# A change to a kernel

A Trainium2 kernel in raw Bass. Each change is traced through the code before it is run; then its result is given, and at the end why.

## The inputs

From the reference program:

~~~python
D_MODEL = 2048
BATCH = 1
SEQ = 256
DEPTH = 1
MIX_WIDTH = D_MODEL
DN_WIDTH = MIX_WIDTH // 2
DN_HEAD_DIM = 128
DN_HEADS = DN_WIDTH // DN_HEAD_DIM
POOL_WIDTH = MIX_WIDTH - DN_WIDTH
POOL_WINDOWS = (2, 4, 8, 16)
POOL_GROUPS = len(POOL_WINDOWS)
POOL_GROUP_DIM = POOL_WIDTH // POOL_GROUPS
SHORT_CONV = 4
CHUNK = 64
D_FF = 5632
FFN_CONV = 3
EPS = 1e-6
IN_WIDTH = 4 * DN_WIDTH + 2 * DN_HEADS + POOL_WIDTH
kernel_name = "hybrid_gdn_pool_convffn"
_drawn_inputs = setup_inputs
def setup_inputs(seed: int = 0) -> dict:
    key = jax.random.key(seed)
    ks = jax.random.split(key, 17)
    nrm = lambda k, shape, s: jax.random.normal(k, shape, dtype=jnp.float32) * s
    L = DEPTH
    dt = jnp.exp(jax.random.uniform(ks[5], (L, DN_HEADS), minval=math.log(1e-3), maxval=math.log(0.1)))
    return {
        "x": nrm(ks[0], (BATCH, SEQ, D_MODEL), 1.0),
        "norm1_w": 1.0 + nrm(ks[1], (L, D_MODEL), 0.02),
        "w_in": nrm(ks[2], (L, D_MODEL, IN_WIDTH), D_MODEL ** -0.5),
        "conv_qkv_w": nrm(ks[3], (L, SHORT_CONV, 3 * DN_WIDTH), SHORT_CONV ** -0.5),
        "a_log": jnp.log(jax.random.uniform(ks[4], (L, DN_HEADS), minval=1.0, maxval=16.0)),
        "dt_bias": dt + jnp.log(-jnp.expm1(-dt)),
        "out_norm_w": 1.0 + nrm(ks[6], (L, DN_HEAD_DIM), 0.02),
        "pool_w": nrm(ks[7], (L, POOL_GROUPS, POOL_GROUP_DIM, POOL_GROUP_DIM), POOL_GROUP_DIM ** -0.5),
        "pool_scale": 1.0 + nrm(ks[8], (L, POOL_WIDTH), 0.02),
        "w_out": nrm(ks[9], (L, MIX_WIDTH, D_MODEL), MIX_WIDTH ** -0.5),
        "norm2_w": 1.0 + nrm(ks[10], (L, D_MODEL), 0.02),
        "w_up": nrm(ks[11], (L, D_MODEL, 2 * D_FF), D_MODEL ** -0.5),
        "conv_ffn_w": nrm(ks[12], (L, FFN_CONV, 2 * D_FF), FFN_CONV ** -0.5),
        "conv_ffn_b": nrm(ks[13], (L, 2 * D_FF), 0.01),
        "w_down": nrm(ks[14], (L, D_FF, D_MODEL), D_FF ** -0.5),
        "final_norm_w": 1.0 + nrm(ks[15], (D_MODEL,), 0.02),
    }
def setup_inputs(seed=0):
    import zlib
    import numpy as np
    out = dict(_drawn_inputs(seed))
    spreads = {}
    factors = {'norm1_w': 3.317,
     'out_norm_w': 24.589,
     'pool_scale': 20.493,
     'norm2_w': 13.902,
     'conv_ffn_b': 27.463,
     'final_norm_w': 7.525}
    for name, (base, spread) in spreads.items():
        noise = np.random.default_rng([zlib.crc32(name.encode()), seed]).standard_normal(out[name].shape)
        drawn = base * np.exp(spread * noise) if base else spread * noise
        out[name] = __import__('jax').numpy.asarray(drawn.astype(out[name].dtype))
    for name, factor in factors.items():
        out[name] = (out[name] * factor).astype(out[name].dtype)
    return out
~~~

## The kernel

This version passes the check below. Parts that the changes do not touch are left out, as marked.

~~~python
from contextlib import ExitStack
import concourse.bass as bass
from concourse import mybir
F32 = mybir.dt.float32
F32R = mybir.dt.float32r
ALU = mybir.AluOpType
ACT = mybir.ActivationFunctionType
P = 128
EPS = 1e-6
PAD = 3
LEVELS = (2, 4, 8, 16, 32)
WINDOWS = (2, 4, 8, 16)
# ... lines 13 to 18 left out
C_COUNT = C_HALF + 2 * P
C_IDENT = C_COUNT + 64
C_ONES = C_IDENT + P
# ... lines 22 to 42 left out
def hybrid_layer(nc, x, norm1_w, w_in, conv_qkv_w, a_log, dt_bias, out_norm_w, pool_w, pool_scale,
                 w_out, norm2_w, w_up, conv_ffn_w, conv_ffn_b, w_down, final_norm_w, table, out):
    SEQ, D = x.shape[1], x.shape[2]
    HEADS = a_log.shape[1]
    DN = HEADS * P
    FF = w_down.shape[1]
    KD = D // P
    KF = FF // P
    TT = SEQ // P
# ... lines 52 to 55 left out
    OUT_B, UP_B, DOWN_B = 10, 14, 36
    DOWN_U, DOWN_T = 4 * DOWN_B, 4 * DOWN_B
    DOWN_STEPS = KF // 4
    PASSES = KD // 4
    IN_COLS = [512 * i for i in range(6)] + [4 * DN + 2 * HEADS + 512 * i for i in range(2)] \
        + [3 * DN + 512 * i for i in range(2)]
    w_in2, w_out2, w_up2, w_down2 = w_in[0], w_out[0], w_up[0], w_down[0]
    x2, out2 = x[0], out[0]
    ctx = ExitStack()
    phase_a = ExitStack()
    with ctx:
        def sb(name, shape, dt=F32, where=ctx):
            return where.enter_context(nc.sbuf_tensor(name, shape, dt))
        def sem(name):
            return ctx.enter_context(nc.semaphore(name))
        ps = ctx.enter_context(nc.psum_tensor("ps", [P, 8, 512], F32))
# ... lines 72 to 75 left out
        xT = sb("xT", [P, KD, SEQ])
        cols = sb("cols", [P, 505])
        ident = sb("ident", [P, P])
        ones = sb("ones", [P, P])
        yb = sb("yb", [P, 4, SEQ])
# ... lines 81 to 85 left out
        cst = sb("cst", [P, C_IDENT], F32, phase_a)
        qkv = sb("qkv", [P, 3, HEADS, SEQ], F32, phase_a)
# ... lines 88 to 94 left out
        gates = sb("gates", [P, 16 * 14 + 16], F32, phase_a)
# ... lines 96 to 99 left out
        xtok = scr[:, 0:2, :]
        h32 = scr[:, 0:2, :].rearrange("p a (t n) -> p (a t) n", n=SEQ)
        staged = scr[:, 2, 0:768].rearrange("p (i n) -> p i n", n=P)
        w_log = scr[:, 2, 1024:1280].rearrange("p (k n) -> p k n", n=16)
# ... lines 104 to 108 left out
        sq_q, sq_k = scr[:, 3, :], scr[:, 2, :]
# ... lines 110 to 113 left out
        S = dt_s[:, :].rearrange("p (h n) -> p h n", n=P)
# ... lines 115 to 123 left out
        rdiag = scr[:, 3, 1024:1280].rearrange("p (a n) -> p a n", n=P)
# ... lines 125 to 128 left out
        g_in, g_beta, g_g = gates[:, 0:32], gcol(2), gcol(3)
        g_t1, g_t2, g_sum, g_eg, g_kt, g_nbeg = gcol(4), gcol(5), gcol(6, 64), gcol(10), gcol(11), gcol(12)
        g_cum, g_tot = g_sum[:, 0:16], g_sum[:, 16:32]
# ... lines 132 to 136 left out
        N1, N2, NF, PSC, ONW, CB, CW, QW = 0, 16, 32, 48, 56, 57, 145, 409
# ... lines 138 to 150 left out
        raw_loaded = [sem("raw_loaded0"), sem("raw_loaded1")]
        hi_split, lo_split = sem("hi_split"), sem("lo_split")
        slabs = sem("slabs")
        copied = sem("copied")
        evacuated = sem("evacuated")
        tapped = sem("tapped")
        tap1, tap2 = sem("tap1"), sem("tap2")
        convolved = sem("convolved")
        silu_done = sem("silu_done")
        product = sem("product")
        product_hi, product_lo = sem("product_hi"), sem("product_lo")
        residual = sem("residual")
        squared, summed = sem("squared"), sem("summed")
# ... lines 164 to 170 stand in the diff
        filled = sem("filled")
        zeroed = sem("zeroed")
        logits, logits_copied, logits_twice, logits_turned = sem("logits"), sem("logits_copied"), sem("logits_twice"), sem("logits_turned")
        gate_chain, minus_abs, gate_exp, gate_log, log_decay = sem("gate_chain"), sem("minus_abs"), sem("gate_exp"), sem("gate_log"), sem("log_decay")
        decay_sums, decay_summed, decay_exps, gates_ready = sem("decay_sums"), sem("decay_summed"), sem("decay_exps"), sem("gates_ready")
        diag_ready = sem("diag_ready")
        qk_sq, qk_sum, qk_root, qk_inv, norm_cols = (sem(n) for n in ("qk_sq", "qk_sum", "qk_root", "qk_inv", "norm_cols"))
        decay_rows, decay_diff, decay_bound, decay_exp, decay_ready, beta_decay, q_row, q_decay = (
            sem(n) for n in ("decay_rows", "decay_diff", "decay_bound", "decay_exp", "decay_ready", "beta_decay", "q_row", "q_decay"))
        kq, lt_ready, qkt_ready, qg_rows, qg_ready = (sem(n) for n in ("kq", "lt_ready", "qkt_ready", "qg_rows", "qg_ready"))
        tt_part, tt_first, t_turned, t_first = sem("tt_part"), sem("tt_first"), sem("t_turned"), sem("t_first")
        l_masked, lx, lx_copied, tlt, t_joined, t_back, tt_copied = (
            sem(n) for n in ("l_masked", "lx", "lx_copied", "tlt", "t_joined", "t_back", "tt_copied"))
        k_tok, k_scaled, v_tok, v_scaled, w_prod, w_copied = (
            sem(n) for n in ("k_tok", "k_scaled", "v_tok", "v_scaled", "w_prod", "w_copied"))
        v_prod, v_copied, so_prod, s_ready, o_copied = (sem(n) for n in ("v_prod", "v_copied", "so_prod", "s_ready", "o_copied"))
        o_sq, o_sum, o_root, o_inv, o_diag, o_row, o_normed, o_gated, o_hi, o_lo = (
            sem(n) for n in ("o_sq", "o_sum", "o_root", "o_inv", "o_diag", "o_row", "o_normed", "o_gated", "o_hi", "o_lo"))
        pool_chain, pooled, pool_prod, pool_out, pool_hi, pool_lo = (
            sem(n) for n in ("pool_chain", "pooled", "pool_prod", "pool_out", "pool_hi", "pool_lo"))
        scaled = sem("scaled")
        y_weighted, y_turned, stored = sem("y_weighted"), sem("y_turned"), sem("stored")
        y_kept = [sem("y_kept_act"), sem("y_kept_dve")]
        y_scaled = [sem("y_scaled_act"), sem("y_scaled_dve")]
        def halves(t, slot, h, k=4):
            n = 1024 // k
            return t[:, slot, :].rearrange("p (k n) -> p k n", k=k)[:, :, n * h:n * h + n]
        SCHEDULE = {4: ("decay_rows", 0), 7: ("q_row", 0), 9: ("kq", 0), 12: ("qg_rows", 0), 13: ("first", 0)}
        for l in range(len(LEVELS)):
# ... lines 200 to 208 stand in the diff
            return 4 if d % 2 == 0 else 0
        def y_piece(g, t):
            return xT[:, 4 * g + 2 * t:4 * g + 2 * t + 2, :].rearrange("p a n -> p (a n)")
        PIECES = [(0, 1, 1), (0, 0, 0), (1, 0, 1), (1, 1, 1), (2, 0, 0), (2, 1, 1), (3, 0, 0), (3, 1, 1)]
        block = ctx.enter_context(nc.Block())
# ... lines 214 to 220 stand in the diff
                sp.dma_start(raw[:, slot, :].rearrange("p (k n) -> p k n", k=k),
                             src.rearrange("(k p) n -> p k n", p=P)).then_inc(raw_loaded[slot], 16)
            def load_block(b, w, c0, order=(0, 1, 2, 3), first=False):
                for i, r in enumerate(order):
                    load(4 * b + i, i % 2, w[512 * r:512 * r + 512, bass.ds(c0, 512)], 4, first and i < 2)
            load_block(0, w_in2, IN_COLS[0], first=True)
            with sp.Fori(1, 6) as i:
                load_block(i, w_in2, i * 512)
            for b in range(6, 10):
                load_block(b, w_in2, IN_COLS[b])
# ... lines 231 to 235 left out
            for d in range(PASSES):
                u, c = DOWN_U + DOWN_STEPS * d, slice(512 * d, 512 * d + 512)
                load(u, u % 2, w_down2[0:512, c], 4)
                with sp.Fori(0, DOWN_STEPS // 2) as i:
# ... lines 240 to 242 left out
            for g, t, e in PIECES:
                done[e] += 1
                sp.wait_ge(y_scaled[e], done[e])
                sp.dma_start(out2[P * t:P * t + P, 512 * g:512 * g + 512], y_piece(g, t)).then_inc(stored, 16)
            sp.wait_ge(stored, 16 * 8)
        @block.gpsimd
        def _(pool):
# ... lines 250 to 256 stand in the diff
            pool.memset(LT, 0.0).then_inc(zeroed, 1)
            pool.wait_ge(decay_summed, 1)
            pool.tensor_tensor(diag_g, times(cst[:, C_EYE2:C_EYE2 + 64], J), over(g_cum, 64), ALU.mult).then_inc(diag_ready, 1)
            pool.wait_ge(norm_cols, 1)
            pool.wait_ge(qk_sum, 1)
            pool.tensor_tensor(diag_b, times(cst[:, C_EYE2:C_EYE2 + 64], J), over(g_brk, 64), ALU.mult).then_inc(diag_ready, 1)
            pool.tensor_tensor(qkt[:, :, :], times(cst[:, C_CAUSAL:C_CAUSAL + 64], J), over(g_rk, 64), ALU.mult).then_inc(diag_ready, 1)
            pool.wait_ge(norm_cols, 2)
            pool.tensor_tensor(diag_q, times(cst[:, C_EYE2:C_EYE2 + 64], J), over(g_qs, 64), ALU.mult).then_inc(diag_ready, 1)
            pool.wait_ge(norm_cols, 3)
            pool.tensor_tensor(diag_eq, times(cst[:, C_EYE2:C_EYE2 + 64], J), over(g_eq, 64), ALU.mult).then_inc(diag_ready, 1)
            pool.wait_ge(qg_rows, PAIRS)
            for l in range(len(LEVELS)):
                for p in range(PAIRS):
# ... lines 271 to 274 left out
                    pool.tensor_tensor(masked[:, js(p), :], LT[:, js(p), :], times(cst[:, C_NM + P * l:C_NM + P * l + P], CHUNKS),
                                       ALU.mult).then_inc(l_masked, 1)
            n = 0
            pool.wait_ge(lx, PAIRS * len(LEVELS))
            for g, w in enumerate(WINDOWS):
# ... lines 280 to 292 left out
                pool.tensor_scalar(mean[:, :, 16:], src[:, :, 16:], 1.0 / w, None, ALU.mult).then_inc(pool_chain, 1)
# ... lines 294 to 298 left out
            with pool.Fori(0, DOWN_B - UP_B) as i:
                for f in range(4):
                    pool.wait_ge(evacuated, 4 * i + 4 * UP_B + f + 1)
                    pool.tensor_tensor(ub[:, f, PAD:], ub[:, f, PAD:], rstd[:, :], ALU.mult).then_inc(scaled, 1)
        @block.scalar
        def _(act_e):
# ... lines 305 to 322 stand in the diff
                    a.wait_ge(raw_loaded[slot], 16 * (use + 1))
                if not (isinstance(u, int) and u < 2):
                    a.wait_ge(slabs, 4 * (u - 2) + 2 * (h + 1))
                copy(halves(w_hi, slot, h, k), halves(raw, slot, h, k)).then_inc(hi_split, 1)
# ... lines 327 to 338 stand in the diff
                    a.activation(yb[:, f, :], ub[:, f, PAD:], ACT.Identity, scale=cols[:, bass.ds(weight + f, 1)],
                                 bias=0.0 if bias is None else cols[:, bass.ds(bias + f, 1)]).then_inc(tapped, 1)
            def post_square(t, n):
                for f in range(4):
                    a.wait_ge(residual, n + f + 1)
                    a.activation(yb[:, f, :], xT[:, bass.ds(t + f, 1), :].rearrange("p a n -> p (a n)"), ACT.Square).then_inc(squared, 1)
# ... lines 345 to 375 stand in the diff
                a.activation(g_t2, g_t2, ACT.Exp).then_inc(gate_exp, 1)
                a.wait_ge(gate_exp, 3)
                a.activation(g_t2, g_t2, ACT.Ln, bias=1.0).then_inc(gate_log, 1)
# ... lines 379 to 384 stand in the diff
                hi(i, 1)
# ... lines 386 to 409 stand in the diff
                for p in range(PAIRS):
                    n = PAIRS * k + p
                    if step == "decay_rows":
                        a.wait_ge(decay_bound, p + 1)
                        a.activation(decay[:, js(p), :], decay[:, js(p), :], ACT.Exp).then_inc(decay_exp, 1)
                    elif step == "first":
# ... lines 416 to 437 left out
                    elif step == "mixer":
                        for f in range(2):
                            a.wait_ge(pool_prod, p + 1)
                            a.activation(uT[:, 2 * p + f, :], ps[:, 4 + p, SEQ * f:SEQ * f + SEQ], ACT.Identity,
                                         scale=cols[:, PSC + 2 * p + f:PSC + 2 * p + f + 1]).then_inc(pool_out, 1)
                if step == "outputs" and k == CHUNKS - 1:
                    for p in range(PAIRS):
                        a.wait_ge(o_copied, PAIRS * k + p + 1)
                        a.activation(sq_o[:, hs(p), :], oT[:, hs(p), :], ACT.Square).then_inc(o_sq, 1)
# ... lines 447 to 452 left out
                    a.wait_ge(slabs, 4 * 36 + 4 * (k + 1))
                    copy(act[:, 4 * k:4 * k + 4, 0:SEQ], uT[:, 4 * k:4 * k + 4, :]).then_inc(pool_hi, 1)
            def z_silu(n):
# ... lines 456 to 465 stand in the diff
                qkv_silu(10 + f // 2, f)
            for q in range(QUARTERS):
                if q in (16, 32, 48):
                    post_copy(20 + q // 4, 92 + q)
                if q in SCHEDULE:
                    act_step(*SCHEDULE[q])
                if q % 2:
                    late_half(q // 2 + 2)
# ... lines 474 to 519 left out
            def act_up_block(b, i, prev, first=False):
                hi(b, 0)
                if prev is not None:
                    free = (product_lo, 4 * i - 3) if prev == "gate" and not first else None
# ... lines 524 to 546 left out
            def hi_down(d, n, i=0):
                u = DOWN_U + DOWN_STEPS * d + n
                for h in range(2):
                    hi_half(u + 2 * i, u // 2 + i, u % 2, h)
            for d in range(PASSES):
                t = 4 * (d - 1)
                hi_down(d, 0)
                if d == 0:
                    post_copy(4 * DOWN_B - 4, 16 * DOWN_B - 4)
                else:
                    post_copy(DOWN_T + t, 4 * (DOWN_U + DOWN_STEPS * d) - 4, (product_lo, 41) if d == 1 else (summed, 16 + t - 3),
                              bank=pass_bank(d - 1))
                hi_down(d, 1)
                if d == 0:
                    post_tap(scaled, 84, CW + 176 + 84, CB + 84)
                else:
                    post_square(t, 16 + t)
                hi_down(d, 2)
                with a.Fori(0, 3) as i:
                    hi_down(d, 3, i)
# ... lines 567 to 579 stand in the diff
            for g, t, e in PIECES:
                if e == 0:
                    a.wait_ge(y_kept[t] if g < 3 else y_turned, g + 1 if g < 3 else 8)
                    a.activation(y_piece(g, t), y_piece(g, t) if g < 3 else ps[:, pass_bank(3) + t, :], ACT.Copy,
                                 scale=y_rstd[:, t:t + 1]).then_inc(y_scaled[0], 1)
        @block.vector
        def _(v):
            def lo_half(u2, slot, h, k=4):
                v.wait_ge(hi_split, u2 + 1)
                v.tensor_tensor(halves(w_lo, slot, h, k), halves(raw, slot, h, k),
                                halves(w_hi, slot, h, k).bitcast(F32), ALU.subtract).then_inc(lo_split, 1)
# ... lines 591 to 598 stand in the diff
                    v.tensor_tensor(ub[:, f, PAD:], ps[:, bank + f, 0:256], yb[:, f, :], ALU.add).then_inc(evacuated, 1)
            def tap(f, back, weight, done, n):
                v.scalar_tensor_tensor(out=yb[:, f, :], in0=ub[:, f, PAD - back:PAD - back + SEQ],
                                       scalar=cols[:, bass.ds(weight + f, 1)], in1=yb[:, f, :],
                                       op0=ALU.mult, op1=ALU.add).then_inc(done, 1)
            def conv_qkv(t):
                for f in range(4):
                    v.wait_ge(tapped, t + f + 1)
                    tap(f, 1, QW + 48 + t, tap1, t)
                for f in range(4):
                    v.wait_ge(tap1, t + f + 1)
                    tap(f, 2, QW + 24 + t, tap2, t)
                for f in range(4):
                    v.wait_ge(tap2, t + f + 1)
                    tap(f, 3, QW + t, convolved, t)
            def conv_ffn(n, t):
                for f in range(4):
                    v.wait_ge(tapped, 24 + n + f + 1)
                    tap(f, 1, CW + 88 + t, tap1, t)
# ... lines 618 to 630 stand in the diff
                    else:
                        v.wait_ge(summed, n + f)
                        v.tensor_tensor(sumsq[:, :], sumsq[:, :], yb[:, f, :], ALU.add).then_inc(summed, 1)
            def split_lo(group, g, n):
# ... lines 635 to 683 stand in the diff
                link(v.scalar_tensor_tensor(out=g_t3, in0=y, scalar=0.0, in1=g_t2, op0=ALU.max, op1=ALU.add))
                for h in range(2):
                    ea = al8[HALF[h]].rearrange("p (j h) -> p h j", h=2)[:, h]
                    sp_h = g_t3[HALF[h]].rearrange("p (j c) -> p j c", c=CHUNKS)
                    last = v.scalar_tensor_tensor(out=g_g[HALF[h]].rearrange("p (j c) -> p j c", c=CHUNKS), in0=sp_h, scalar=-1.0,
                                                  in1=over(ea, CHUNKS), op0=ALU.mult, op1=ALU.mult)
                last.then_inc(log_decay, 1)
# ... lines 691 to 712 stand in the diff
            v.tensor_tensor(g_brk, g_beta, g_rk, ALU.mult).then_inc(norm_cols, 1)
            v.tensor_scalar(g_qs, g_rq, QSCALE, None, ALU.mult).then_inc(norm_cols, 1)
            v.wait_ge(norm_cols, 2)
            v.wait_ge(decay_exps, 3)
            v.tensor_tensor(g_eq, g_eg, g_qs, ALU.mult).then_inc(norm_cols, 1)
            v.scalar_tensor_tensor(out=g_nbeg, in0=g_brk, scalar=-1.0, in1=g_eg, op0=ALU.mult, op1=ALU.mult)
            v.tensor_tensor(g_kt, g_kt, g_rk, ALU.mult).then_inc(gates_ready, 1)
            def dve_step(step, k):
                if step == "decay_rows":
                    for p in range(PAIRS):
                        v.wait_ge(decay_rows, p + 1)
                        v.tensor_tensor(decay[:, js(p), :], ps[:, 4 + p, 0:SEQ].rearrange("p (j n) -> p j n", n=64),
                                        over(g_cum[:, js(p)], 64), ALU.subtract).then_inc(decay_diff, 1)
# ... lines 726 to 729 left out
                    for p in range(PAIRS):
                        v.wait_ge(decay_exp, p + 1)
                        v.tensor_tensor(decay[:, js(p), :], decay[:, js(p), :], qkt[:, js(p), :], ALU.mult).then_inc(decay_ready, 1)
                    for p in range(PAIRS):
                        v.wait_ge(decay_ready, p + 1)
                        v.tensor_tensor(bdec[:, js(p), :], ps[:, 4 + p, SEQ:].rearrange("p (j n) -> p j n", n=64),
                                        decay[:, js(p), :], ALU.mult).then_inc(beta_decay, 1)
# ... lines 737 to 799 left out
                if step == "o_sums":
# ... lines 801 to 803 left out
                    for p in range(PAIRS):
                        v.tensor_tensor(diag_o[:, 4 * p:4 * p + 4, :], times(ident[:, :], 4), over(g_ro[:, 4 * p:4 * p + 4], P),
                                        ALU.mult).then_inc(o_diag, 1)
                if step == "o_rows":
                    for p in range(PAIRS):
                        v.wait_ge(o_row, p + 1)
                        v.tensor_tensor(oT[:, hs(p), :], oT[:, hs(p), :], pbank(p, SEQ), ALU.mult).then_inc(o_normed, 1)
                    gate_heads(0)
            def gate_heads(g):
                v.wait_ge(silu_done, 28 + 4 * g)
                for p in (2 * g, 2 * g + 1):
# ... lines 815 to 824 stand in the diff
                    for f in range(4):
                        t = 20 + q // 4 + f
                        v.wait_ge(copied, t + 1)
                        v.tensor_tensor(uT[:, t - 24, :], ps[:, f, 0:256], yb[:, f, :], ALU.add).then_inc(evacuated, 1)
                if q == 48:
                    post_add(32)
                if q in SCHEDULE:
                    dve_step(*SCHEDULE[q])
                if q % 2:
                    late_half(q // 2 + 2)
# ... lines 835 to 911 left out
            def lo_down(d, n, i=0):
                u = DOWN_U + DOWN_STEPS * d + n
                for h in range(2):
                    lo_half(2 * u + h + 4 * i, u % 2, h)
            def post_weight(g):
                for t in range(4 * g, 4 * g + 4):
                    v.wait_ge(squared, 16 + t + 1)
                    v.tensor_scalar(xT[:, t, :], xT[:, t, :], cols[:, NF + t:NF + t + 1], None, ALU.mult).then_inc(y_weighted, 1)
            for d in range(PASSES):
# ... lines 921 to 930 left out
                else:
                    post_residual(t, 16 + t, DOWN_T + t)
                lo_down(d, 2)
                if d:
                    post_sum(16 + t, d == 1)
                    post_weight(d - 1)
                with v.Fori(0, 3) as i:
                    lo_down(d, 3, i)
# ... lines 939 to 952 stand in the diff
            v.wait_ge(rstd_ready, 2)
            for g, t, e in PIECES:
                if e == 1:
                    v.wait_ge(y_kept[t] if g < 3 else y_turned, g + 1 if g < 3 else 8)
                    v.tensor_scalar(y_piece(g, t), y_piece(g, t) if g < 3 else ps[:, pass_bank(3) + t, :], y_rstd[:, t:t + 1], None,
                                    ALU.mult).then_inc(y_scaled[1], 1)
        @block.tensor
        def _(t_e):
            t = t_e
            def slab(slot, f, k, x, start, stop, bank):
# ... lines 963 to 965 left out
                for n in range(k):
                    c = slice(P * f, P * f + P)
                    t.matmul(ps[:, bank, :], wh[:, n, c], x[n], start=start and n == 0, stop=False)
                    last = t.matmul(ps[:, bank, 0:SEQ], wl[:, n, c], x[n][:, 0:SEQ], start=False, stop=stop and n == k - 1)
                return last
            def quarter(b, i, f):
# ... lines 972 to 974 left out
                    t.wait_ge(evacuated, 4 * b + f - 3)
                slab(i % 2, f, 4, [act[:, 4 * i + n, :] for n in range(4)], i == 0, i == 3, f).then_inc(slabs, 1)
# ... lines 977 to 1011 stand in the diff
                                start=True, stop=True)
            last.then_inc(logits_turned, 1)
            with t.Fori(1, 5) as b:
                for i in range(4):
                    unit(b, i)
            t.wait_ge(log_decay, 1)
            t.matmul(ps[:, 5, 64:80], cst[:, C_TRI:C_TRI + P], g_g, start=True, stop=True)
            t.matmul(ps[:, 5, 80:96], cst[:, C_BLOCK:C_BLOCK + P], g_g, start=True, stop=True)
            for h in range(2):
                last = t.matmul(ps[:, 5, 96 + 16 * h:112 + 16 * h], cst[:, C_HALF + P * h:C_HALF + P * h + P], g_g, start=True, stop=True)
            last.then_inc(decay_sums, 1)
            for i in range(4):
                unit(5, i)
            for k, sq in enumerate((sq_q, sq_k)):
                t.wait_ge(qk_sq, k + 1)
                for j in range(J):
                    last = t.matmul(ps[:, 5, 128 + 16 * k + j:129 + 16 * k + j], sq[:, P * j:P * j + P], ones[:, 0:1], start=True, stop=True)
# ... lines 1029 to 1031 left out
            def pe_step(step, k):
                for p in range(PAIRS):
                    bank = 4 + p
                    n = PAIRS * k + p
                    if step == "decay_rows":
# ... lines 1037 to 1039 left out
                        broadcast(ps[:, bank, SEQ:], cst[:, C_BLOCK:C_BLOCK + P], diag_b, p).then_inc(decay_rows, 1)
                    elif step == "q_row":
                        t.wait_ge(diag_ready, 4)
                        t.wait_ge(beta_decay, p + 1)
                        broadcast(ps[:, bank, 0:SEQ], cst[:, C_BLOCK:C_BLOCK + P], diag_q, p).then_inc(q_row, 1)
# ... lines 1045 to 1220 left out
~~~

## The check

Each version is built for the chip and then run in the instruction-level simulator with its race detector on. The run must end, and the outputs must be finite and agree with the reference within bounds. A version can fail by a data race, a semaphore race, a deadlock, NaN or inf, wrong values, a read of memory that it has not written, or a refusal by the build. The simulator fills memory that was never written with NaN and refuses most reads of bytes that still belong to an earlier tile.

## Change 1, to the kernel above

~~~diff
--- before.py
+++ after.py
@@ -164,7 +164,9 @@
         normed = sem("normed")
         act_hi, act_lo = sem("act_hi"), sem("act_lo")
         rstd_ready, sums_ready, root_ready = sem("rstd_ready"), sem("sums_ready"), sem("root_ready")
-        x_loaded, cst_loaded, par_loaded, pool_w_loaded = sem("x_loaded"), sem("cst_loaded"), sem("par_loaded"), sem("pool_w_loaded")
+        x_loaded = [sem("x_loaded0"), sem("x_loaded1")]
+        ident_loaded, ones_loaded, cst_loaded, norms_loaded, par_loaded, pool_w_loaded = (
+            sem(n) for n in ("ident_loaded", "ones_loaded", "cst_loaded", "norms_loaded", "par_loaded", "pool_w_loaded"))
         x_turned, x_copied_act, x_copied_dve = sem("x_turned"), sem("x_copied_act"), sem("x_copied_dve")
         par_turned, cols_ready = sem("par_turned"), sem("cols_ready")
         x_squared, x_root, x_rstd, x_diag, rstd_rows = sem("x_squared"), sem("x_root"), sem("x_rstd"), sem("x_diag"), sem("rstd_rows")
@@ -200,9 +202,9 @@
             SCHEDULE[15 + 3 * l], SCHEDULE[16 + 3 * l] = ("lx", l), ("join", l)
             if l < len(LEVELS) - 1:
                 SCHEDULE[17 + 3 * l] = ("turn", l)
-        SCHEDULE.update({30: ("k_tok", 0), 31: ("v_tok", 0), 33: ("w", 0)})
+        SCHEDULE.update({29: ("k_tok", 0), 31: ("v_tok", 0), 34: ("w", 0)})
         for c in range(CHUNKS):
-            SCHEDULE[35 + 3 * c], SCHEDULE[36 + 3 * c] = ("values", c), ("outputs", c)
+            SCHEDULE[36 + 3 * c], SCHEDULE[37 + 3 * c] = ("values", c), ("outputs", c)
         SCHEDULE.update({48: ("mixer", 0), 50: ("o_sums", 0), 53: ("mix_split", 0), 55: ("o_rows", 0), 57: ("mix_split", 1)})
         QUARTERS = 64
         def pass_bank(d):
@@ -214,7 +216,8 @@
         @block.sync
         def _(sp):
             for t in range(TT):
-                sp.dma_start(xtok[:, t, :], x2[P * t:P * t + P, :]).then_inc(x_loaded, 16)
+                sp.dma_start(xtok[:, t, :], x2[P * t:P * t + P, :]).then_inc(x_loaded[t], 16)
+            sp.wait_ge(norms_loaded, 16 * 5)
             def load(u, slot, src, k, first=False):
                 if not first:
                     sp.wait_ge(lo_split, 2 * (u - 1))
@@ -250,7 +253,7 @@
             pool.memset(eps[:, :], EPS)
             pool.memset(vnew[:, :, :, :], 0.0)
             pool.memset(ub[:, :, 0:PAD], 0.0).then_inc(filled, 1)
-            pool.wait_ge(cst_loaded, 48)
+            pool.wait_ge(cst_loaded, 16)
             pool.wait_ge(logits, 1)
             pool.wait_ge(act_hi, 4)
             pool.wait_ge(act_lo, 4)
@@ -305,18 +308,19 @@
             a = act_e
             def copy(o, i):
                 return a.activation(o, i, ACT.Copy)
-            a.dma_start(ident[:, :], table[:, C_IDENT:C_IDENT + P]).then_inc(cst_loaded, 16)
-            a.dma_start(ones[:, :], table[:, C_ONES:C_ONES + P]).then_inc(cst_loaded, 16)
-            a.dma_start(cst[:, :], table[:, 0:C_IDENT]).then_inc(cst_loaded, 16)
-            for tile, r, v, k in [(0, N1, norm1_w[0], 16), (0, N2, norm2_w[0], 16), (0, NF, final_norm_w, 16),
-                                  (0, PSC, pool_scale[0], 8), (0, ONW, out_norm_w[0], 1), (1, 0, conv_ffn_b[0], 88)]:
-                a.dma_start(staged[r:r + k, tile, :], v.rearrange("(t p) -> t p", p=P)).then_inc(par_loaded, 16)
+            a.dma_start(ident[:, :], table[:, C_IDENT:C_IDENT + P]).then_inc(ident_loaded, 16)
+            for r, v, k in [(N1, norm1_w[0], 16), (N2, norm2_w[0], 16), (NF, final_norm_w, 16), (PSC, pool_scale[0], 8),
+                            (ONW, out_norm_w[0], 1)]:
+                a.dma_start(staged[r:r + k, 0, :], v.rearrange("(t p) -> t p", p=P)).then_inc(norms_loaded, 16)
+            a.dma_start(ones[:, :], table[:, C_ONES:C_ONES + P]).then_inc(ones_loaded, 16)
+            a.dma_start(w_log, w_in2[:, 4 * DN:4 * DN + 2 * HEADS].rearrange("(k p) n -> p k n", p=P)).then_inc(par_loaded, 16)
+            a.dma_start(staged[0:88, 1, :], conv_ffn_b[0].rearrange("(t p) -> t p", p=P)).then_inc(par_loaded, 16)
             for t in range(3):
                 a.dma_start(staged[0:88, 2 + t, :], conv_ffn_w[0, t, :].rearrange("(t p) -> t p", p=P)).then_inc(par_loaded, 16)
             a.dma_start(staged[0:96, 5, :], conv_qkv_w[0].rearrange("j (t p) -> (j t) p", p=P)).then_inc(par_loaded, 16)
-            a.dma_start(w_log, w_in2[:, 4 * DN:4 * DN + 2 * HEADS].rearrange("(k p) n -> p k n", p=P)).then_inc(par_loaded, 16)
             a.dma_start(al8, a_log[0:1, :].to_broadcast([P, 8])).then_inc(par_loaded, 16)
             a.dma_start(dt8, dt_bias[0:1, :].to_broadcast([P, 8])).then_inc(par_loaded, 16)
+            a.dma_start(cst[:, :], table[:, 0:C_IDENT]).then_inc(cst_loaded, 16)
             a.dma_start(pw, pool_w[0].rearrange("g (k p) n -> p g k n", p=P)).then_inc(pool_w_loaded, 16)
             def hi_half(u, use, slot, h, k=4):
                 if h == 0:
@@ -327,12 +331,15 @@
             def hi(b, i, k=4):
                 for h in range(2):
                     hi_half(4 * b + i, 2 * b + i // 2, i % 2, h, k)
-            def post_copy(t, slab, free=None, bank=0):
+            def post_copy(t, slab, free=None, bank=0, n=None):
                 for f in range(4):
                     a.wait_ge(slabs, slab + f + 1)
                     if free is not None:
                         a.wait_ge(free[0], free[1] + f)
                     copy(yb[:, f, :], ps[:, bank + f, 256:512]).then_inc(copied, 1)
+                    if n is not None:
+                        a.wait_ge(residual, n + f + 1)
+                        a.activation(yb[:, f, :], xT[:, n - KD + f, :], ACT.Square).then_inc(squared, 1)
             def post_tap(ready, t, weight, bias):
                 for f in range(4):
                     a.wait_ge(ready, t + f + 1)
@@ -345,31 +352,36 @@
             def split_hi(group, g, n):
                 a.wait_ge(normed, n + 4 * g + 4)
                 copy(act[:, 4 * g:4 * g + 4, 0:SEQ], group).then_inc(act_hi, 1)
-            a.wait_ge(x_loaded, 32)
             for t in range(TT):
+                a.wait_ge(x_loaded[t], 16)
                 if t:
                     a.wait_ge(x_squared, t)
                 a.activation(sqx, xtok[:, t, :], ACT.Square, accum_out=sq_acc[:, t:t + 1]).then_inc(x_squared, 1)
             a.wait_ge(x_squared, 2)
             a.wait_ge(filled, 1)
             a.activation(sq_acc[:, :], sq_acc[:, :], ACT.Sqrt, scale=1.0 / D, bias=eps[:, 0:1]).then_inc(x_root, 1)
-            for i in range(0, 8, 2):
-                a.wait_ge(x_turned, i + 1)
+            def copy_x(i):
+                a.wait_ge(x_turned, i + 3)
                 copy(xT[:, 2 * i:2 * i + 2, :], ps[:, i, :].rearrange("p (t n) -> p t n", n=SEQ)).then_inc(x_copied_act, 1)
-            for g in range(4):
-                split_hi(h32[:, 4 * g:4 * g + 4, :], g, 0)
+            copy_x(3)
             hi(0, 0)
+            split_hi(h32[:, 0:4, :], 0, 0)
+            copy_x(4)
+            copy_x(5)
+            split_hi(h32[:, 4:8, :], 1, 0)
             hi(0, 1)
+            split_hi(h32[:, 8:12, :], 2, 0)
+            hi(0, 2)
+            split_hi(h32[:, 12:16, :], 3, 0)
+            hi(0, 3)
             a.wait_ge(logits, 1)
             copy(lg, ps[0:16, 4, 0:SEQ]).then_inc(logits_copied, 1)
             a.wait_ge(logits_copied, 1)
             for d in range(2):
                 last = copy(lgd[:, :, d, :], lg.rearrange("p (c n) -> p c n", n=64))
             last.then_inc(logits_twice, 1)
-            hi(0, 2)
-            hi(0, 3)
             def gates_act():
-                a.wait_ge(par_loaded, 16 * 13)
+                a.wait_ge(par_loaded, 16 * 8)
                 a.activation(al8, al8, ACT.Exp).then_inc(gate_exp, 1)
                 a.wait_ge(minus_abs, 1)
                 a.activation(g_t1, g_in[:, 0:16], ACT.Exp, scale=-1.0).then_inc(gate_exp, 1)
@@ -379,6 +391,14 @@
             def qkv_silu(pair, f):
                 a.activation(by_problem[:, bass.ds(pair, 1), :, f % 2, :].rearrange("p a c n -> p (a c) n"),
                              yb[:, f, :].rearrange("p (c n) -> p c n", n=64), ACT.Silu).then_inc(silu_done, 1)
+            def norms_act():
+                a.wait_ge(silu_done, 16)
+                for d, k in ((sq_q, 0), (sq_k, 1)):
+                    a.activation(d, qkv[:, k].rearrange("p h n -> p (h n)"), ACT.Square).then_inc(qk_sq, 1)
+                a.wait_ge(decay_summed, 1)
+                a.activation(g_eg, g_cum, ACT.Exp).then_inc(decay_exps, 1)
+                a.activation(g_kt, g_kt, ACT.Exp).then_inc(decay_exps, 1)
+                a.activation(g_sum[:, 32:64], g_sum[:, 32:64], ACT.Exp).then_inc(decay_exps, 1)
             def act_qkv_block(i, gates=False, norms=False):
                 hi(i, 0)
                 post_copy(4 * i - 4, 16 * i - 4)
@@ -386,24 +406,22 @@
                 post_tap(evacuated, 4 * i - 4, QW + 72 + 4 * i - 4, None)
                 if gates:
                     gates_act()
+                if norms:
+                    norms_act()
                 hi(i, 2)
                 for f in range(4):
                     a.wait_ge(convolved, 4 * i - 4 + f + 1)
                     qkv_silu(2 * i - 2 + f // 2, f)
                 hi(i, 3)
-                if norms:
-                    a.wait_ge(silu_done, 16)
-                    for d, k in ((sq_q, 0), (sq_k, 1)):
-                        a.activation(d, qkv[:, k].rearrange("p h n -> p (h n)"), ACT.Square).then_inc(qk_sq, 1)
-                    a.wait_ge(decay_summed, 1)
-                    a.activation(g_eg, g_cum, ACT.Exp).then_inc(decay_exps, 1)
-                    a.activation(g_kt, g_kt, ACT.Exp).then_inc(decay_exps, 1)
-                    a.activation(g_sum[:, 32:64], g_sum[:, 32:64], ACT.Exp).then_inc(decay_exps, 1)
             act_qkv_block(1, gates=True)
             with a.Fori(2, 5) as i:
                 act_qkv_block(i)
             act_qkv_block(5, norms=True)
+            def late_half(c):
+                hi_half(24 + c // 2, 12 + c // 4, (c // 2) % 2, c % 2)
+            late_half(0)
             post_copy(20, 92)
+            late_half(1)
             a.wait_ge(qk_sum, 1)
             a.activation(g_norm, ps[:, 5, 128:160], ACT.Sqrt, bias=eps[:, 0:1]).then_inc(qk_root, 1)
             def act_step(step, k):
@@ -456,10 +474,6 @@
                 for f in range(4):
                     a.wait_ge(evacuated, 32 + n + f + 1)
                     a.activation(zT[:, n + f, :], ub[:, f, PAD:], ACT.Silu).then_inc(silu_done, 1)
-            def late_half(c):
-                hi_half(24 + c // 2, 12 + c // 4, (c // 2) % 2, c % 2)
-            late_half(0)
-            late_half(1)
             post_tap(evacuated, 20, QW + 72 + 20, None)
             for f in range(4):
                 a.wait_ge(convolved, 20 + f + 1)
@@ -567,13 +581,12 @@
                     hi_down(d, 4, i)
                 if d == 0:
                     product_split_hi(10)
-                else:
+                hi_down(d, 9)
+                hi_down(d, 10)
+                if d:
                     a.wait_ge(y_turned, 2 * d)
                     copy(y_piece(d - 1, 0), ps[:, pass_bank(d - 1), :]).then_inc(y_kept[0], 1)
-                hi_down(d, 9)
-                hi_down(d, 10)
-            post_copy(DOWN_T + 12, 4 * (DOWN_U + DOWN_STEPS * PASSES) - 4, (summed, 16 + 9), bank=pass_bank(3))
-            post_square(12, 28)
+            post_copy(DOWN_T + 12, 4 * (DOWN_U + DOWN_STEPS * PASSES) - 4, (summed, 16 + 9), bank=pass_bank(3), n=28)
             a.wait_ge(sums_ready, 2)
             a.activation(y_rstd[:, :], ps[:, 6, 0:TT], ACT.Sqrt, scale=1.0 / D, bias=eps[:, 0:1]).then_inc(root_ready, 1)
             a.wait_ge(rstd_ready, 2)
@@ -591,8 +604,8 @@
             def lo(b, i, k=4):
                 for h in range(2):
                     lo_half(8 * b + 2 * i + h, i % 2, h, k)
-            def post_add(t, used=None, bank=0):
-                for f in range(4):
+            def post_add(t, used=None, bank=0, tiles=range(4)):
+                for f in tiles:
                     v.wait_ge(copied, t + f + 1)
                     if used is not None:
                         v.wait_ge(used[0], used[1] + f)
@@ -618,13 +631,13 @@
                 for f in range(4):
                     v.wait_ge(tap1, 24 + n + f + 1)
                     tap(f, 2, CW + t, convolved, t)
-            def post_residual(t, n, evac):
-                for f in range(4):
+            def post_residual(t, n, evac, tiles=range(4)):
+                for f in tiles:
                     v.wait_ge(evacuated, evac + f + 1)
                     x_t = xT[:, bass.ds(t + f, 1), :]
                     v.tensor_tensor(x_t, x_t, ub[:, f:f + 1, PAD:], ALU.add).then_inc(residual, 1)
-            def post_sum(n, first=False):
-                for f in range(4):
+            def post_sum(n, first=False, tiles=range(4)):
+                for f in tiles:
                     v.wait_ge(squared, n + f + 1)
                     if first and f == 0:
                         v.tensor_copy(sumsq[:, :], yb[:, f, :]).then_inc(summed, 1)
@@ -635,49 +648,54 @@
                 v.wait_ge(act_hi, n + g + 1)
                 v.tensor_tensor(act[:, 4 * g:4 * g + 4, SEQ:], group, act[:, 4 * g:4 * g + 4, 0:SEQ].bitcast(F32),
                                 ALU.subtract).then_inc(act_lo, 1)
-            for i in range(1, 8, 2):
-                v.wait_ge(x_turned, i + 1)
+            for i in (6, 7, 0, 1, 2):
+                v.wait_ge(x_turned, (i - 6) % 8 + 1)
                 v.tensor_copy(xT[:, 2 * i:2 * i + 2, :], ps[:, i, :].rearrange("p (t n) -> p t n", n=SEQ)).then_inc(x_copied_dve, 1)
             v.wait_ge(x_root, 1)
             v.reciprocal(sq_acc[:, :], sq_acc[:, :]).then_inc(x_rstd, 1)
             v.wait_ge(x_rstd, 1)
-            v.wait_ge(cst_loaded, 48)
+            v.wait_ge(ident_loaded, 16)
             for t in range(TT):
                 v.tensor_scalar(rdiag[:, t, :], ident[:, :], sq_acc[:, t:t + 1], None, ALU.mult).then_inc(x_diag, 1)
             v.wait_ge(par_turned, 1)
-            v.tensor_copy(cols[:, :], ps[:, 0, 0:505]).then_inc(cols_ready, 1)
+            v.tensor_copy(cols[:, 0:57], ps[:, 6, 0:57]).then_inc(cols_ready, 1)
             v.wait_ge(cols_ready, 1)
             v.wait_ge(rstd_rows, 1)
-            v.wait_ge(x_turned, 8)
             v.wait_ge(x_squared, 2)
-            v.wait_ge(x_copied_act, 4)
-            v.wait_ge(x_copied_dve, 4)
-            for t in range(KD):
-                v.scalar_tensor_tensor(out=h32[:, t, :], in0=xT[:, t, :], scalar=cols[:, N1 + t:N1 + t + 1],
-                                       in1=ps[:, 1, 0:SEQ], op0=ALU.mult, op1=ALU.mult).then_inc(normed, 1)
-            for g in range(4):
-                split_lo(h32[:, 4 * g:4 * g + 4, :], g, 0)
+            v.wait_ge(x_copied_dve, 5)
             for i in range(4):
+                for g in {0: (0, 1), 1: (), 2: (2,), 3: (3,)}[i]:
+                    if g:
+                        v.wait_ge(x_copied_act, 1 if g == 1 else 3)
+                    for t in range(4 * g, 4 * g + 4):
+                        v.scalar_tensor_tensor(out=h32[:, t, :], in0=xT[:, t, :], scalar=cols[:, N1 + t:N1 + t + 1],
+                                               in1=ps[:, 7, 0:SEQ], op0=ALU.mult, op1=ALU.mult).then_inc(normed, 1)
+                split_lo(h32[:, 4 * i:4 * i + 4, :], i, 0)
                 lo(0, i)
+            v.wait_ge(par_turned, 2)
+            v.tensor_copy(cols[:, 57:505], ps[:, 6, 57:505]).then_inc(cols_ready, 1)
+            v.wait_ge(cols_ready, 2)
             chained = [0]
             def link(ins):
                 chained[0] += 1
                 ins.then_inc(gate_chain, 1)
                 v.wait_ge(gate_chain, chained[0])
-            def gates_dve():
+            def gates_in():
                 heads = g_in.rearrange("p (k j c) -> p k j c", k=2, c=CHUNKS)
                 v.wait_ge(logits_turned, 1)
                 for h in range(2):
                     last = v.tensor_copy(heads[HALF[h]], ps[HALF[h], 5, 0:64].rearrange(
                         "p (c k j h) -> p h k j c", c=CHUNKS, k=2, h=2)[:, h])
                 link(last)
-                v.wait_ge(par_loaded, 16 * 13)
+                v.wait_ge(par_loaded, 16 * 8)
                 for h in range(2):
                     bias = dt8[HALF[h]].rearrange("p (j h) -> p h j", h=2)[:, h]
                     last = v.tensor_tensor(heads[HALF[h], 1], heads[HALF[h], 1], over(bias, CHUNKS), ALU.add)
                 link(last)
                 y = g_in[:, 16:32]
                 v.scalar_tensor_tensor(out=g_t2, in0=y, scalar=-1.0, in1=y, op0=ALU.mult, op1=ALU.min).then_inc(minus_abs, 1)
+            def gates_out():
+                y = g_in[:, 16:32]
                 v.wait_ge(gate_log, 1)
                 link(v.tensor_scalar(g_t1, g_t1, 1.0, None, ALU.add))
                 link(v.reciprocal(g_beta, g_t1))
@@ -691,22 +709,28 @@
             def dve_qkv_block(i, gates=False, first=False, sums=False):
                 lo(i, 0)
                 post_add(4 * i - 4, None if first else (convolved, 4 * i - 7))
-                lo(i, 1)
-                conv_qkv(4 * i - 4)
-                if gates:
-                    gates_dve()
-                lo(i, 2)
                 if sums:
                     v.wait_ge(decay_sums, 1)
                     link(v.tensor_copy(g_sum, ps[:, 5, 64:128]))
                     v.tensor_tensor(g_kt, g_tot, g_cum, ALU.subtract).then_inc(decay_summed, 1)
+                if gates:
+                    gates_in()
+                lo(i, 1)
+                conv_qkv(4 * i - 4)
+                if gates:
+                    gates_out()
+                lo(i, 2)
                 lo(i, 3)
             v.wait_ge(filled, 1)
             dve_qkv_block(1, gates=True, first=True)
             with v.Fori(2, 5) as i:
                 dve_qkv_block(i)
             dve_qkv_block(5, sums=True)
+            def late_half(c):
+                lo_half(48 + c, (c // 2) % 2, c % 2)
+            late_half(0)
             post_add(20, (convolved, 17))
+            late_half(1)
             v.wait_ge(qk_root, 1)
             v.reciprocal(g_norm, g_norm).then_inc(qk_inv, 1)
             v.wait_ge(qk_inv, 1)
@@ -815,10 +839,6 @@
                     v.wait_ge(o_normed, p + 1)
                     v.scalar_tensor_tensor(out=oT[:, hs(p), :], in0=oT[:, hs(p), :], scalar=cols[:, ONW:ONW + 1], in1=zT[:, hs(p), :],
                                            op0=ALU.mult, op1=ALU.mult).then_inc(o_gated, 1)
-            def late_half(c):
-                lo_half(48 + c, (c // 2) % 2, c % 2)
-            late_half(0)
-            late_half(1)
             conv_qkv(20)
             for q in range(QUARTERS):
                 if q in (16, 32):
@@ -939,14 +959,15 @@
                     lo_down(d, 4, i)
                 if d == 0:
                     product_split_lo(10)
-                else:
+                lo_down(d, 9)
+                lo_down(d, 10)
+                if d:
                     v.wait_ge(y_turned, 2 * d)
                     v.tensor_copy(y_piece(d - 1, 1), ps[:, pass_bank(d - 1) + 1, :]).then_inc(y_kept[1], 1)
-                lo_down(d, 9)
-                lo_down(d, 10)
-            post_add(DOWN_T + 12, (residual, 16 + 9), bank=pass_bank(3))
-            post_residual(12, 28, DOWN_T + 12)
-            post_sum(28)
+            for f in range(4):
+                post_add(DOWN_T + 12, (residual, 16 + 9), bank=pass_bank(3), tiles=(f,))
+                post_residual(12, 28, DOWN_T + 12, tiles=(f,))
+                post_sum(28, tiles=(f,))
             post_weight(3)
             v.wait_ge(root_ready, 2)
             v.reciprocal(y_rstd[:, :], y_rstd[:, :]).then_inc(rstd_ready, 1)
@@ -977,35 +998,40 @@
             def unit(b, i):
                 for f in range(4):
                     quarter(b, i, f)
-            t.wait_ge(cst_loaded, 48)
-            t.wait_ge(x_loaded, 32)
-            for i in range(8):
-                for n in range(4):
-                    last = t.transpose(ps[:, i, P * n:P * n + P], xtok[:, n % 2, P * (2 * i + n // 2):P * (2 * i + n // 2) + P], ident[:, :])
-                last.then_inc(x_turned, 1)
-            t.wait_ge(par_loaded, 16 * 13)
-            t.wait_ge(x_copied_act, 1)
-            at = 0
-            for tile, rows in enumerate((57, 88, 88, 88, 88, 96)):
-                last = t.transpose(ps[:, 0, at:at + rows], staged[0:rows, tile, :], ident[0:rows, 0:rows])
-                at += rows
-            last.then_inc(par_turned, 1)
-            t.wait_ge(x_copied_dve, 1)
+            t.wait_ge(ident_loaded, 16)
+            for n in range(TT):
+                t.wait_ge(x_loaded[n], 16)
+                for i in (6, 7, 0, 1, 2, 3, 4, 5) if n else range(8):
+                    for k in range(2):
+                        last = t.transpose(ps[:, i, SEQ * k + P * n:SEQ * k + P * n + P], xtok[:, n, P * (2 * i + k):P * (2 * i + k) + P],
+                                           ident[:, :])
+                    if n:
+                        last.then_inc(x_turned, 1)
+            t.wait_ge(norms_loaded, 16 * 5)
+            t.wait_ge(x_copied_dve, 2)
+            t.transpose(ps[:, 6, 0:57], staged[0:57, 0, :], ident[0:57, 0:57]).then_inc(par_turned, 1)
+            t.wait_ge(ones_loaded, 16)
             for n in range(TT):
                 t.wait_ge(x_diag, n + 1)
-                last = t.matmul(ps[:, 1, P * n:P * n + P], ones[:, :], rdiag[:, n, :], start=True, stop=True)
+                last = t.matmul(ps[:, 7, P * n:P * n + P], ones[:, :], rdiag[:, n, :], start=True, stop=True)
             last.then_inc(rstd_rows, 1)
+            t.wait_ge(x_copied_dve, 5)
+            t.wait_ge(x_copied_act, 1)
+            for i in range(4):
+                t.wait_ge(act_lo, i + 1)
+                unit(0, i)
+                if i == 2:
+                    t.wait_ge(par_loaded, 16 * 8)
+                    at = CB
+                    for tile, rows in ((1, 88), (2, 88), (3, 88), (4, 88), (5, 96)):
+                        last = t.transpose(ps[:, 6, at:at + rows], staged[0:rows, tile, :], ident[0:rows, 0:rows])
+                        at += rows
+                    last.then_inc(par_turned, 1)
             t.wait_ge(normed, KD)
             t.wait_ge(x_copied_act, 3)
             for k in range(KD):
                 last = t.matmul(ps[0:16, 4, 0:SEQ], w_log[:, k, :], h32[:, k, :], start=k == 0, stop=k == KD - 1)
             last.then_inc(logits, 1)
-            t.wait_ge(cols_ready, 1)
-            t.wait_ge(x_copied_act, 4)
-            t.wait_ge(x_copied_dve, 4)
-            for i in range(4):
-                t.wait_ge(act_lo, i + 1)
-                unit(0, i)
             t.wait_ge(logits_twice, 1)
             for c in range(CHUNKS):
                 last = t.matmul(ps[:, 5, 16 * c:16 * c + 16], lgd[:, c].rearrange("p d n -> p (d n)"), ident[0:16, 0:16],
~~~

### Trace

1. Hunks in order.
- Semaphores: `x_loaded` becomes two; `ident_loaded`, `ones_loaded`, `norms_loaded` are new.
- `SCHEDULE`: k_tok 30→29, w 33→34, values and outputs one later.
- SP: one semaphore per x tile, plus a wait on `norms_loaded`.
- Pool: `cst_loaded` 48→16.
- ACT: DMAs reordered and split by semaphore; `post_copy` gains `n`; copy_x/hi/split_hi interleave; `norms_act` and the late halves move earlier; y_kept moves after `hi_down(d, 10)`.
- DVE: helpers gain `tiles`; banks 6,7,0,1,2 are copied; cols come in two parts from bank 6; norm and split interleave; gates are split; sums and late halves move; the tail runs per tile.
- PE: new waits, transpose order 6,7,0..5, parameters to bank 6, rstd to bank 7, units before logits.

2. DMA counts. `norms_loaded` has 5 DMAs, wait 80. `par_loaded` has w_log, ffn_b, three ffn_w, qkv, al8, dt8: 8, wait 128. Rows are 16+16+16+8+1 = 57, then 57+4*88+96 = 505, and CB=57, CW=145, QW=409 agree. Each wait needs its full total, as the Trainium skill (DMA: Bandwidth & Descriptors) requires.

3. Transposes. PE raises `x_turned` 1..8 for banks 6,7,0,1,2,3,4,5. DVE waits `(i - 6) % 8 + 1` = 1,2,3,4,5. ACT `copy_x(3)`, (4), (5) wait 6,7,8. Both match. Bank 6 is reused after `x_copied_dve` 2, which also frees bank 7.

4. Does h32 overwrite xtok too early, now that `x_turned` 8 is gone from DVE? h32 tiles 0..7 are row 0 and 8..15 row 1 of scr. DVE waits `rstd_rows`, raised by a PE matmul behind all transposes, and `x_squared` 2 covers ACT's reads. xT tiles 6,7 need copy_x(3) and have `x_copied_act` 1; tiles 8..11 need count 3 and wait for it. Closed.

5. Start-up cycle? DVE i=0 norms groups 0 and 1 (normed 8), then split_lo(0) needs act_hi 1, and lo(0,0) needs hi(0,0). ACT runs hi(0,0), split_hi 0 (normed 4), split_hi 1 (normed 8), hi(0,1). For hi(0,2), slabs 2 and 4 come from unit(0,0), which needs act_lo 1 and slot 0. At i=3 normed is 16, then unit(0,3), logits, and ACT's wait. No cycle appears.

6. Second cols part: PE writes bank 6 57:505 after unit(0,2), whose act_lo 3 follows DVE's wait on `cols_ready` 1, so the first read is finished. DVE waits `cols_ready` 2 before evacuating; ACT taps wait `evacuated`. Closed.

7. Who orders each table read now? Formerly PE held `t.wait_ge(cst_loaded, 48)` at its start, covering ident, ones and cst. The new PE code waits `ident_loaded` 16 and `ones_loaded` 16. The table itself is written by `a.dma_start(cst[:, :], table[:, 0:C_IDENT]).then_inc(cst_loaded, 16)`, now near the end of the ACT issues. PE still reads it: `t.matmul(ps[:, 5, 64:80], cst[:, C_TRI:C_TRI + P], g_g, ...)`, then C_BLOCK and C_HALF.

8. Does another wait carry that order? PE's immediate wait is `log_decay` 1, from DVE in gates_out. DVE's former `cst_loaded` 48 is now `ident_loaded` 16. Its chain is logits_turned (PE), `par_loaded` 128, gate_log (ACT), filled (Pool), par_turned, act_hi and hi_split. ACT's gates wait `par_loaded`, minus_abs and gate_exp, none from cst. Pool raises `filled` before its own `cst_loaded` 16; the next Pool signal, `zeroed`, is not waited for in the printed DVE code up to log_decay. SP waits norms_loaded and lo_split. `par_loaded` belongs to other DMAs, issued before cst, so even queue order would not help; the Trainium skill (DMA: Bandwidth & Descriptors) says DMAs on one queue are not ordered in completion and only the completion semaphore is. Lines 963-965 and 972-974, inside slab and quarter, are left out; their place points to weights, lo_split and evacuated. The printed stretch from logits_turned to the cst matmul has no such wait. The first cst read on PE is therefore unordered with the DMA that writes it.

9. Gates and sums. gates_in needs logits_turned, raised before PE's block loop; gates_out needs gate_log, issued by ACT before hi(1,2). In block 5, decay_sums follows unit(4,3), whose lo is done. DVE's bank 5 copy precedes lo(5,3), hence unit(5,3) and the qk sums. `silu_done` 16 is reached in block 4. No fault.

10. Late halves: c=0 waits slabs 4*22+2 = 90 and c=1 waits 92, both from unit(5,2); post_copy then needs 93..96. DVE needs hi_split 49 and 50. The engines place them in the same order, so no cycle.

11. Schedule keys: lx 15..27, join 16..28, turn 17..26, k_tok 29, v_tok 31, w 34, values 36,39,42,45, outputs 37,40,43,46, mixer 48. No key collides and step order is kept. The step bodies' own waits are mostly left out.

12. Tail: for f=0 ACT waits slab and summed 25, copies, then waits residual 29 before Square overwrites yb; DVE has read yb by then. xT index is 28-16+f = 12+f. For f=3, squared 32 feeds post_sum with summed 31. The moved y_kept copies still precede hi/lo of the next pass's slab 0, which first reuses that bank pair. Closed.

13. Weighing: counts, aliases and cycles close. What remains is step 7: PE's reads of `cst` for the decay sums have lost their wait. In time the DMA probably lands well before, so values may be right, yet nothing orders the two accesses, and the race detector should report them on every schedule. The forecast is a data race between the cst DMA and the first C_TRI matmul; the doubt is a wait in the few unprinted PE lines.

Verdict before the run: it fails with a data race (chance of passing: 10 in 100).

### Result

The version failed with a data race.

~~~text
RaceCondition: Single-core race (core 0)
READ(cst) without proper synchronization with prior op WRITE(cst) that updates cst_loaded to 16, but this READ only waited on cst_loaded >= 0. The prior op is SDMA packets on HWDGE queue of Activation (qActDynamicHW) engines 0,1,2,3,4,5,6,7,8,9,10,11,12,13,14,15 (#15 on engine 0).
Prior Instruction I-601 : ACT DMACopy out=[dt.float32@cst_set:[[1344, 128], [1, 1344]]] in=[dt.float32@in_table_set:[[1600, 128], [1, 1344]]] queue=qActDynamicHW mode=Copy oob_is_err=True cce_op=AluOpType.bypass single_packet=False ant_dge_precooked=True  update:S[cst_loaded]+=16
Current Instruction I-4487 :  PE Matmult wait:S[log_decay]>=1 out=[dt.float32@ps_set+2624:[[4096, 128], [1, 16]]] in=[dt.float32@gates_set+48:[[240, 128], [1, 16]], dt.float32@cst_set+896:[[1344, 128], [1, 128]]] start_tensor_calc=True stop_tensor_calc=True tile_size=(128, 128) tile_position=(0, 0) 
~~~

## Trying a fix

Steps 7 and 8 found this: the message's READ(cst), I-4487, is PE's C_TRI matmul waiting only `log_decay` 1; its WRITE, I-601, raises `cst_loaded`. PE must wait for 16 before its first cst read, which also heads the chain to DVE through `decay_sums`; Pool already waits.

~~~diff
--- before.py
+++ after.py
@@ -1041,4 +1041,5 @@
                 for i in range(4):
                     unit(b, i)
+            t.wait_ge(cst_loaded, 16)
             t.wait_ge(log_decay, 1)
             t.matmul(ps[:, 5, 64:80], cst[:, C_TRI:C_TRI + P], g_g, start=True, stop=True)
~~~

One DMA now raises `cst_loaded`, so 16 is its full count, and it depends on no compute engine: the added wait cannot close a cycle. All later PE reads of `cst` follow it in program order, and DVE follows through `decay_sums`. The remaining risk is a second fault hidden behind this early stop, likely in left-out lines that read constants or reuse scratch after the moved `norms_act`. The printed orders check out, so a pass is expected. Chance of passing: 86 in 100.

The patched version passed the check.

The run confirms that the one missing wait was the fault that stopped the check; the patched version was not run on a chip. The patch cures the race: the decay-sum matmuls now follow the table's DMA. It keeps the split and holds back only those matmuls and the PE work behind them until the table has landed. The wait could also stand beside `t.wait_ge(ones_loaded, 16)`, but would then hold back PE's start-up units too.

## Why change 1 failed

The deciding rule is from the Trainium skill (DMA: Bandwidth & Descriptors): only the full completion increment shows that a DMA's data has landed. PE's opening wait for 48, the total of three DMAs, used to cover each of PE's later reads of the table.

On a chip nothing would hold PE back if that DMA were late, and the decay sums would use wrong bytes; the long run of earlier work makes that unlikely in practice (not run).

The trace in hindsight. The forecast was right. Steps 7 and 8 decided it, and they hold. Step 13's "on every schedule" agrees with the message, which objects to a missing wait and not to timing. Step 8 rested in part on the omitted lines inside `slab` and `quarter`; the message's `cst_loaded >= 0` settles that PE held no such wait. Step 11 left the step bodies open; the pass of the patched version, which adds one wait, shows that the check finds no further fault in the new schedule, the per-tile tail and the bank order.

To carry over. When a change splits one load semaphore into several or moves a load later, list for each loaded buffer every engine that reads it, and find on that engine, or in the chain it waits on, a wait for the full count of the semaphore that the buffer's load raises.
